# A change to a kernel

A Trainium2 kernel in raw Bass. Each change is traced through the code before it is run; then its result is given, and at the end why.

## The inputs

From the reference program:

~~~python
D_MODEL = 1024
BATCH = 1
SEQ = 512
DEPTH = 2
CTX_LEN = 256
GRID_W = 64
N_MIXERS = 3
EPS = 1e-6
ROPE_THETA = 10000.0
GLA_HEADS = 4
GLA_DK = D_MODEL // 2 // GLA_HEADS
GLA_DV = D_MODEL // GLA_HEADS
GLA_GATE_RANK = 16
GLA_TAU = 16.0
GLA_CHUNK = 64
DIFF_HD = 64
DIFF_HEADS = D_MODEL // (2 * DIFF_HD)
DIFF_QBLOCK = 128
SSD_DINNER = 2 * D_MODEL
SSD_HEADDIM = 64
SSD_HEADS = SSD_DINNER // SSD_HEADDIM
SSD_STATE = 128
SSD_GROUPS = 4
SSD_CONV = 5
SSD_CHUNK = 128
PEER_KEYS = 128
PEER_EXPERTS = PEER_KEYS * PEER_KEYS
PEER_HEADS = 8
PEER_DKEY = 256
PEER_TOPK = 16
PEER_CHUNK = 128
kernel_name = "hybrid_gla_diffattn_ssd_peer_dit"
~~~

The reference program's inputs, by name, type and shape:

~~~text
x: float32 [1, 512, 1024]
c: float32 [1, 1024]
ctx: float32 [1, 256, 1024]
c_ctx: float32 [1024]
norm1_g: float32 [2, 1024]
norm2_g: float32 [2, 1024]
w_mod: float32 [2, 1024, 6144]
b_mod: float32 [2, 6144]
peer_wq: float32 [2, 1024, 2048]
peer_subkeys: float32 [2, 2, 128, 128]
peer_u: float32 [2, 16384, 1024]
peer_v: float32 [2, 16384, 1024]
gla_w_in: float32 [1, 1024, 3104]
gla_w_alpha: float32 [1, 2, 16, 512]
gla_b_alpha: float32 [1, 2, 512]
gla_norm_g: float32 [1, 256]
gla_w_out: float32 [1, 1024, 1024]
diff_w_in: float32 [1, 1024, 3072]
diff_lambda: float32 [1, 4, 64]
diff_norm_g: float32 [1, 128]
diff_w_out: float32 [1, 1024, 1024]
ssd_w_in: float32 [0, 1024, 5184]
ssd_conv_w: float32 [0, 5, 3072]
ssd_conv_b: float32 [0, 3072]
ssd_dt_bias: float32 [0, 2, 32]
ssd_a_log: float32 [0, 2, 32]
ssd_d: float32 [0, 32]
ssd_norm_g: float32 [0, 2048]
ssd_w_out: float32 [0, 2048, 1024]
final_g: float32 [1024]
~~~

## The kernel

This version passes the check below. Parts that the changes do not touch are left out, as marked.

~~~python
import itertools
import math
from contextlib import ExitStack
import numpy as np
import concourse.bass as bass
from concourse import mybir
from concourse.alu_op_type import AluOpType as ALU
F32 = mybir.dt.float32
F32R = mybir.dt.float32r
U32 = mybir.dt.uint32
ACT = mybir.ActivationFunctionType
AX = mybir.AxisListType
ds = bass.ds
P = 128
D = 1024
C = D // P
NCTX = 256
# ... lines 18 to 29 left out
CTX_CHUNKS = NCTX // P
FORWARD = list(range(CHUNKS))
BACKWARD = list(range(CTX_CHUNKS))[::-1] + list(range(CTX_CHUNKS, CHUNKS))[::-1]
NMASK = 2 * LEVELS + 1
HD = 64
DIFF_HEADS = D // (2 * HD)
GRID_W = 64
LAMBDA_INIT = 0.8 - 0.6 * math.exp(-0.3 * 1)
HEADS = 8
# ... lines 39 to 44 stand in the diff
QUAD = 4
TURN_UNITS = 2 * KEYS // QUAD
TURN_MOD, TURN_GLA, TURN_ATT, TURN_OUT = 4, 12, 4, (16, 12)
OUT_SLOTS = 4
TG = 32
MIXER_ARENA = 40288
PART_ARENA = 4 * D
KEYS_AHEAD = 2 * C * P + 2 * P
BEST = T // P * 2 * HEADS * TOPK * 2
PEER_ARENA = MIXER_ARENA - (U_SLOTS + V_SLOTS) * D - PART_ARENA - BEST
LOWEST = -3.0e38
# ... lines 56 to 99 left out
class Chain:
    def __init__(self, sem):
        self.sem, self.base, self.n, self.turn = sem, 0, 0, None
    def loop(self, turn, per):
        self.turn, self.per = turn, per
    def inc(self, ins):
        ins.then_inc(self.sem, 1)
        self.n += 1
    def wait(self, engine):
        at = self.base + self.n
        engine.wait_ge(self.sem, at if self.turn is None else self.turn * self.per + at)
    def done(self, engine, ins):
        self.inc(ins)
        self.wait(engine)
# ... lines 114 to 117 left out
def build(nc, a, out):
    ctx = ExitStack()
    with ctx:
# ... lines 121 to 124 left out
        B = Names()
        B.a, B.out = a, out
        held, kept, B.used = {}, {}, []
# ... lines 128 to 132 left out
        def kept_sem(name):
            if name not in kept:
                kept[name] = sem(name)
            return kept[name]
        B.sem, B.kept = stage_sem, kept_sem
        B.u_in, B.v_in = ([sem(f"peer_{x}_row_in{s}") for s in range(n)] for x, n in (("u", U_SLOTS), ("v", V_SLOTS)))
        B.rows_before = 0
        B.u_rows = [nc.dram_tensor(f"u_rows{layer}", (KEYS * KEYS, D), F32, kind="Internal").ap() for layer in range(DEPTH)]
        B.ps = ctx.enter_context(nc.psum_tensor("ps", [P, 8, 512], F32))
        B.h = sb("hidden", C * T)[:, :].rearrange("p (c t) -> p c t", c=C)
        with nc.sbuf_tensor("mixer_in_parts", [P, C * T], F32R) as whole:
            B.x_r = whole[:, :].rearrange("p (c t) -> p c t", c=C)
        B.x = sb("mixer_in", C * T)[:, :].rearrange("p (c t) -> p c t", c=C)
        B.mod = sb("modulation", DEPTH * 6 * C * 2)[:, :].rearrange("p (l k c s) -> p l k c s", l=DEPTH, k=6, s=2)
        small = sb("small", 4 * C + C + 5 * 2)
        B.gains = small[:, 0:5 * C].rearrange("p (n c) -> p n c", n=5)
        B.mod_bias = sb("mod_bias", DEPTH * 6 * C)[:, :]
        B.cond = sb("cond", 2 * C)[:, :].rearrange("p (c s) -> p c s", s=2)
        B.ident = sb("identity", P)
        B.ones = sb("ones", P)
# ... lines 153 to 157 left out
        B.xr = sb("ffn_in_parts", 2 * C * T, F32R)[:, :].rearrange("p (s c t) -> p s c t", s=2, c=C)
        with nc.sbuf_tensor("spare_arena", [P, PART_ARENA], F32) as whole:
            B.spare_arena = whole
        B.part_arena = sb("part_arena", PART_ARENA, F32R)
        B.best = sb("best", BEST)
        with nc.sbuf_tensor("peer_part_arena", [P, PEER_ARENA], F32R) as whole:
            B.peer_arena_r = whole
        B.peer_arena = sb("peer_arena", PEER_ARENA)
        B.g_dram = nc.dram_tensor("gates", (T // TG, P, KEYS * TG), F32, kind="Internal").ap()
# ... lines 167 to 171 left out
        B.start_loads = [(B.h, a["hidden"]), (small[:, 0:5 * C], a["gains"]), (B.ident[:, :], a["ident"])]
        stages = [make(modulation)]
        for layer, segs in ((0, (CTX, LAT)), (1, (LAT,))):
# ... lines 175 to 224 left out
class Arena:
    def __init__(self, ap):
        self.ap, self.at = ap, 0
    def take(self, width, dt=None):
        v = self.ap[:, self.at:self.at + width]
        self.at += width
        return v if dt is None else v.bitcast(dt)
class ModTiles:
    def __init__(self, B, arenas, name, first, per, at):
        self.B, self.first, self.per = B, first, per
# ... lines 235 to 250 left out
    def add(self, dve, n, tiles):
        at = ds(self.first + n * tiles, tiles)
        dve.tensor_tensor(self.B.mod.rearrange("p l k c s -> p (l k c) s")[:, at, :], self.out[:, 0:tiles, :],
                          self.B.mod_bias[:, at].unsqueeze(2).to_broadcast([P, tiles, 2]), ALU.add).then_inc(self.added, 1)
class RowTurner:
    def __init__(self, B, layer, first, count, inside, outside):
        self.first, self.count, self.inside, self.outside = first, count, inside, outside
# ... lines 258 to 262 left out
    def load(self, queue, n):
        s = n % len(self.inside)
        quad, half = divmod(self.first + n, 2)
# ... lines 266 to 283 left out
    def follow(self, queue, n):
        quad, half = divmod(self.first + n, 2)
# ... lines 286 to 296 left out
def modulation(B):
    SIZES = (1, 1, 2, 4, 4, 4)
    FIRST = [sum(SIZES[:n]) for n in range(len(SIZES))]
    ar = Arena(B.mixer_arena)
# ... lines 301 to 306 left out
    def sync(sp):
# ... lines 308 to 313 left out
        for to, at in B.start_loads:
            sp.dma_start(to, at).then_inc(start_in, 16)
# ... lines 316 to 320 left out
    def tensor(pe):
        pe.wait_ge(cond_ready, 1)
        for m in range(2 * C):
            if m in FIRST:
                pe.wait_ge(w_in[FIRST.index(m)], 16)
# ... lines 326 to 339 left out
def norm(B, layer, gain, shift, scale, segs, split=0, ahead=None):
    dst = B.x
    ar = Arena(B.peer_arena if split else B.mixer_arena)
# ... lines 343 to 348 left out
    used, squared, root, chain_s, scaled, shifted, high, low, row_mm, row_ev = (
        B.sem(x) for x in ("used", "squared", "root", "chain", "scaled", "shifted", "high", "low", "row_mm", "row_ev"))
    rows_at = t0 + n - split * P
    def scalar(act):
# ... lines 353 to 355 left out
        act.wait_ge(chain_s, 2 if len(segs) == 1 else 3)
        act.activation(r[:, t0:t0 + n], ms[:, t0:t0 + n], ACT.Sqrt).then_inc(root, 1)
        if shift is not None:
            for c in range(C):
# ... lines 360 to 363 left out
                ins.then_inc(shifted, 1)
                if split:
                    act.wait_ge(shifted, c + 1)
                    act.copy(B.xr[:, 0, c, t0:t0 + n], dst[:, c, t0:t0 + n]).then_inc(high, 1)
    def tensor(pe):
        pe.sem_inc(used, 2)
# ... lines 370 to 375 left out
        if split:
            for c in range(C):
                pe.wait_ge(shifted, c + 1)
# ... lines 379 to 384 left out
    def vector(dve):
        chain = Chain(chain_s)
# ... lines 387 to 397 left out
        for c in range(C):
            for (s0, m, which) in segs:
                ins = dve.scalar_tensor_tensor(out=dst[:, c, s0:s0 + m], in0=B.h[:, c, s0:s0 + m],
# ... lines 401 to 403 left out
        if split:
            for c in range(C):
                dve.wait_ge(high, c + 1)
                dve.tensor_tensor(B.xr[:, 1, c, t0:t0 + n], dst[:, c, t0:t0 + n],
                                  B.xr[:, 0, c, t0:t0 + n].bitcast(F32), ALU.subtract).then_inc(low, 1)
                dve.wait_ge(low, c + 1)
# ... lines 410 to 412 left out
    def refined_reciprocal(dve, chain, r, ms, tmp):
        chain.wait(dve)
# ... lines 415 to 423 left out
def gla(B, project_ahead):
    H, DV2 = GLA_HEADS, GLA_DV // P
    ar = Arena(B.mixer_arena)
# ... lines 427 to 458 left out
    (const_in, w_in, wv_in, lo_mm, lo_ev, u_mm, u_ev, z_chain, z_act, la_ok, passed,
     eb_mm, eb_ok, kd_ok, kt_mm, kt_ok, st_mm, st_ok,
     ex_mm, ex_ok, rf_ok, rb_ok, sc_mm, sc_read, pt_ok, fkt_mm, fkt_ok, fst_mm, fst_ok,
     o_mm, o_ev, sq_ok, ms_mm, ms_ok, root_ok, silu_ok, head_ok, dve_chain) = (
        B.kept("gla_" + x) if x in ("const_in", "w_in", "wv_in") else B.sem(x) for x in names)
# ... lines 464 to 466 left out
    UNITS = [(K, CTX), (Z, (1, 0)), (Q, CTX), (Z, (1, 1)), (G0, CTX), (Z, (0, 0)), (G1, CTX), (Z, (0, 1)),
# ... lines 468 to 497 left out
    def ahead(sp):
# ... lines 499 to 543 left out
    def tensor(pe):
# ... lines 545 to 555 left out
        def unit(h, par, u, pieces=(0, 1)):
            what, part = UNITS[u]
# ... lines 558 to 578 left out
        def head(h, par, first, last):
# ... lines 580 to 618 left out
            for c in FORWARD:
# ... lines 620 to 646 left out
                for n in range(DV2):
                    half = slice(n * P, n * P + P)
# ... lines 649 to 657 left out
        for n, (s0, m, _) in enumerate((CTX, LAT)):
# ... lines 659 to 667 left out
    def scalar(act):
        def unit(h, par, u):
            what, part = UNITS[u]
            bank = unit_bank(par, u)
            act.wait_ge(u_mm, NU * h + u + 1)
            if what == Z:
                to = la[par][:, half_chunks(part)]
# ... lines 675 to 740 left out
        for n, (s0, m, _) in enumerate((CTX, LAT)):
# ... lines 742 to 748 left out
    def vector(dve):
        chain = Chain(dve_chain)
        def log_gates(h, par, u):
            dve.wait_ge(z_act, place(h, u))
            to = la[par][:, half_chunks(UNITS[u][1])]
            dve.scalar_tensor_tensor(out=to, in0=ps[:, unit_bank(par, u), 0:3 * P], scalar=0.0, in1=to,
                                     op0=ALU.min, op1=ALU.subtract).then_inc(la_ok, 1)
        def finish(h):
# ... lines 757 to 773 left out
            chain.wait(dve)
# ... lines 775 to 780 left out
        def head(h, par, first, last):
# ... lines 782 to 785 left out
            for s, c in enumerate(BACKWARD):
# ... lines 787 to 795 left out
                if s < NB:
                    dve.wait_ge(st_mm, NB * h + s + 1)
                    to = s_b[:, BACKWARD[s + 1], :]
                    if s == 0:
                        dve.tensor_copy(to, ps[:, 5, P:P + GLA_DV]).then_inc(st_ok, 1)
                    else:
                        dve.wait_ge(st_ok, NB * h + s)
                        dve.scalar_tensor_tensor(out=to, in0=s_b[:, c, :], scalar=e[:, 0:1],
                                                 in1=ps[:, 5, P:P + GLA_DV], op0=ALU.mult, op1=ALU.add).then_inc(st_ok, 1)
# ... lines 805 to 812 left out
            for c in FORWARD:
                here = slice(c * P, c * P + P)
# ... lines 815 to 824 left out
                dve.tensor_tensor(q_f, q[par][:, here], dec_f[:, TO_START * P:TO_START * P + P], ALU.mult).then_inc(rf_ok, 1)
# ... lines 826 to 829 left out
                if c < CHUNKS - 1:
                    dve.wait_ge(fst_mm, (CHUNKS - 1) * h + c + 1)
                    to = s_f[(c + 1) % 2]
                    if c == 0:
                        dve.tensor_copy(to, ps[:, 5, P:P + GLA_DV]).then_inc(fst_ok, 1)
                    else:
                        dve.wait_ge(fst_ok, (CHUNKS - 1) * h + c)
                        dve.scalar_tensor_tensor(out=to, in0=s_f[c % 2], scalar=dec_f[:, TO_START * P + P - 1:TO_START * P + P],
                                                 in1=ps[:, 5, P:P + GLA_DV], op0=ALU.mult, op1=ALU.add).then_inc(fst_ok, 1)
                dve.wait_ge(sc_read, CHUNKS * h + c + 1)
                dve.tensor_reduce(pT, masked.rearrange("p (n i) -> p i n", n=NMASK), AX.X, ALU.add).then_inc(pt_ok, 1)
# ... lines 841 to 848 left out
        for _ in finish(H - 1):
            pass
    def gpsimd(pool):
        def head(h, par, first, last):
            pool.wait_ge(u_ev, NP * h + QK_DONE)
            for c in FORWARD:
                here = slice(c * P, c * P + P)
                pool.wait_ge(ex_ok, 2 * CHUNKS * h + 2 * c + 2)
                for n in range(LEVELS):
                    at = dec_b[:, n * P:n * P + P]
                    pool.tensor_tensor(block(at, n, 0), block(q[par][:, here], n, 0), block(at, n, 0), ALU.mult)
                    ins = pool.tensor_tensor(block(at, n, 1), block(k[par][:, here], n, 1), block(at, n, 1), ALU.mult)
                ins.then_inc(rb_ok, 1)
        heads(pool, head)
    return {"ahead": ahead, "sync": sync, "tensor": tensor, "scalar": scalar, "vector": vector, "gpsimd": gpsimd}
def project_out(B, w_dram, t_first, layer, segs):
    ar = Arena(B.mixer_arena)
# ... lines 866 to 875 left out
    def ahead(sp, n):
# ... lines 877 to 895 left out
    def vector(dve):
        dve.sem_inc(added, 2)
        for n in range(C):
# ... lines 899 to 901 left out
            for (s0, m, which) in segs:
                h = B.h[:, n, s0:s0 + m]
                ins = dve.scalar_tensor_tensor(out=h, in0=B.ps[:, 2 * (n % 2) + which, 0:m],
                                               scalar=B.mod[:, layer, 2, n, which:which + 1], in1=h, op0=ALU.mult, op1=ALU.add)
            ins.then_inc(added, 1)
    return {"ahead": ahead, "sync": sync, "tensor": tensor, "vector": vector}
def attention(B, project_ahead):
    H, QT, KT = DIFF_HEADS, NLAT // P, T // P
    ar = Arena(B.mixer_arena)
# ... lines 911 to 925 left out
    (const_in, w_in0, w_in1, u_mm, u_ev, turn_mm, turn_read, cos_chain, qk_ok, s_mm, max_ok,
     exp_ok, p_ok, at_mm, at_ev, o_mm, o_ev, o_used, sq_ok, ms_mm, ms_ok, root_ok,
     lam_a, lam_b, lam_chain, soft_chain, finish_chain) = (
        B.kept("att_" + x) if x in ("const_in", "w_in0", "w_in1") else B.sem(x) for x in names)
# ... lines 930 to 948 left out
    def ahead(sp):
        weights(sp, 0)
        for to, name in ((cos, "cos"), (sin, "sin"), (swap, "swap"), (lam_in, "diff_lambda"), (ngain, "diff_norm_g")):
            sp.dma_start(to, B.a[name]).then_inc(const_in, 16)
# ... lines 953 to 972 left out
    def tensor(pe):
# ... lines 974 to 1008 left out
        def head(h, par, first, last):
# ... lines 1010 to 1017 left out
            if not first:
                pe.wait_ge(exp_ok, 2 * QT * h)
# ... lines 1020 to 1022 left out
            for t in range(QT):
# ... lines 1024 to 1026 left out
                if t + 1 < QT:
                    pe.wait_ge(exp_ok, 2 * QT * h + 2 * t + 2)
# ... lines 1029 to 1055 left out
    def scalar(act):
        def unit(n, par, u):
# ... lines 1058 to 1062 left out
            to = {Q: raw[0], KL: raw[1], KC: k[par][:, 0:NCTX], V0: v[par][:, 0:4, :].rearrange("p n v -> p (n v)"),
                  V1: v[par][:, 4:6, :].rearrange("p n v -> p (n v)")}[u]
            act.copy(to, ps[:, BANK[u], 0:NLAT if u in (Q, KL, V0) else NCTX]).then_inc(u_ev, 1)
# ... lines 1066 to 1068 left out
        def head(h, par, first, last):
            def exps(t):
                if t >= 2 or not first:
                    act.wait_ge(at_mm, QT * h + t - 1)
                for m in range(2):
                    act.wait_ge(max_ok, 2 * QT * h + 2 * t + m + 1)
                    act.activation(p[t % 2][m].rearrange("p (n k) -> p n k", n=2), ps[:, 2 * m:2 * m + 2, 0:384], ACT.Exp,
                                   bias=stat[t % 2][m][:, 1:2], scale=HD ** -0.5,
                                   accum_out=stat[t % 2][m][:, 2:3]).then_inc(exp_ok, 1)
# ... lines 1078 to 1106 left out
    def vector(dve):
        soft, fin, lam_steps = Chain(soft_chain), Chain(finish_chain), Chain(lam_chain)
        def unit(n, par, u):
# ... lines 1110 to 1117 left out
            to = q[par] if z == 0 else k[par][:, NCTX:]
            dve.tensor_tensor(to, raw[z], turned[z], ALU.add).then_inc(qk_ok, 1)
        def finish(h):
            fin.loop(h, 5)
            dve.wait_ge(ms_mm, h + 1)
            dve.tensor_scalar(ms, ps[:, 6, :], 1.0 / (2 * HD), EPS, ALU.mult, ALU.add).then_inc(ms_ok, 1)
# ... lines 1124 to 1137 left out
        def head(h, par, first, last):
# ... lines 1139 to 1148 left out
            for t in range(QT):
                s0, s1 = stat[t % 2]
                dve.wait_ge(exp_ok, 2 * QT * h + 2 * t + 2)
# ... lines 1152 to 1154 left out
                dve.scalar_tensor_tensor(out=p[t % 2][0], in0=p[t % 2][0], scalar=s0[:, 3:4], in1=p[t % 2][1],
                                         op0=ALU.mult, op1=ALU.add).then_inc(p_ok, 1)
# ... lines 1157 to 1170 left out
        dve.sem_inc(lam_a, 1)
        dve.wait_ge(lam_b, 1)
        lam_steps.done(dve, dve.tensor_tensor(lam[:, 4:5], lam[:, 3:4], lam[:, 2:3], ALU.subtract))
        lam_steps.done(dve, dve.tensor_scalar(lam[:, 4:5], lam[:, 4:5], -LAMBDA_INIT, None, ALU.add))
        lam_steps.done(dve, dve.tensor_scalar(ngain, ngain, 1.0 - LAMBDA_INIT, None, ALU.mult))
        prologue(unit)
        for n in range(BEFORE):
            turner.turn(dve, n)
        heads(dve, head)
        for _ in finish(H - 1):
            pass
    return {"ahead": ahead, "sync": sync, "tensor": tensor, "scalar": scalar, "vector": vector}
# ... lines 1183 to 1188 stand in the diff
    top, top_i = best_of(B, tiles)
    ar, parts = Arena(B.peer_arena), Arena(B.part_arena)
    w_raw = [ar.take(C * P) for _ in range(2)]
    keys = ar.take(2 * P).rearrange("p (z k) -> p z k", z=2)
    w = [parts.take(2 * C * P).rearrange("p (s c n) -> p s c n", s=2, c=C) for _ in range(2)]
    q = [ar.take(T) for _ in range(2)]
    rest = ar.take(tiles * P).rearrange("p (n k) -> p n k", n=tiles)
    found = ar.take(tiles * TOPK).rearrange("p (n k) -> p n k", n=tiles)
    found_i = ar.take(tiles * TOPK, U32).rearrange("p (n k) -> p n k", n=tiles)
    w_in, w_before = [B.kept(f"keys_w_in{s}") for s in range(2)], 16 * HEADS * layer
    names = ("const_in", "w_high", "w_split", "q_mm", "q_ev", "s_mm", "s_ev", "chain", "passed")
# ... lines 1200 to 1205 stand in the diff
        dve.sem_inc(passed, 1)
    def load(sp, j, z):
        sp.dma_start(w_raw[z], B.a["peer_wq"][layer, j].rearrange("p c n -> p (c n)")).then_inc(w_in[z], 16)
    def ahead(sp):
        sp.dma_start(keys, B.a["subkeys"][layer]).then_inc(const_in, 16)
        for z in range(2):
            load(sp, z, z)
    def sync(sp):
        for j in range(2, 2 * HEADS):
            sp.wait_ge(w_split, j + 1)
            load(sp, j, j % 2)
    def tensor(pe):
# ... lines 1218 to 1233 left out
        pe.sem_inc(q_mm, 2)
        pe.wait_ge(const_in, 16 * layer + 16)
# ... lines 1236 to 1244 left out
    def scalar(act):
        act.sem_inc(q_ev, 2)
# ... lines 1247 to 1250 left out
        def take(j, z):
            act.wait_ge(s_ev, j + 1)
            act.wait_ge(q_mm, j + 3)
            for (s0, m, which) in segs:
                ins = act.copy(q[z][:, s0 - t0:s0 - t0 + m], ps[:, Q_BANK[z] + which, 0:m])
            ins.then_inc(q_ev, 1)
# ... lines 1257 to 1262 left out
        for z in range(2):
            take(2 * HEADS - 2 + z, z)
    def gpsimd(pool):
        pool.sem_inc(w_split, 2)
        with pool.Fori(0, HEADS) as i:
            for z in range(2):
                pool.wait_ge(w_high, 2 * i + z + 1)
                pool.tensor_tensor(w[z][:, 1].rearrange("p c n -> p (c n)"), w_raw[z],
                                   w[z][:, 0].rearrange("p c n -> p (c n)").bitcast(F32), ALU.subtract).then_inc(w_split, 1)
    def vector(dve):
# ... lines 1273 to 1279 stand in the diff
                first = [found[:, t, 0:8] for t in range(tiles)]
                last = [found[:, t, 8:16] for t in range(tiles)]
                settle(dve)
                for t in range(tiles):
                    chain.inc(dve.max(first[t], scores[t]))
                chain.wait(dve)
                settle(dve)
                for t in range(tiles):
                    chain.inc(dve.max_index(found_i[:, t, 0:8], first[t], scores[t]))
                    chain.inc(dve.match_replace(rest[:, t, :], first[t], scores[t], LOWEST))
                chain.wait(dve)
                dve.sem_inc(s_ev, 1)
                for t in range(tiles):
                    chain.inc(dve.max(last[t], rest[:, t, :]))
                chain.wait(dve)
                settle(dve)
                for t in range(tiles):
                    chain.inc(dve.max_index(found_i[:, t, 8:16], last[t], rest[:, t, :]))
                chain.wait(dve)
# ... lines 1299 to 1304 stand in the diff
    t0, n_tok = segs[0][0], sum(seg[1] for seg in segs)
    tiles, ns = n_tok // P, SPARSE_TILES[layer]
    nd = tiles - ns
    dense_tok, rows_at = nd * P, t0 + nd * P
    steps = ns * PAIRS
    LOT, LOT_ACT = 8, 4
    LOTS, PER_TILE = P // LOT, PAIRS // GROUP
    BATCH = nd * LOTS
    BUFS = 5
    AHEAD = 6
# ... lines 1315 to 1322 stand in the diff
    score, act_out, share = ([ar.take(PAIRS) for _ in range(2)] for _ in range(3))
# ... lines 1324 to 1331 stand in the diff
    turned = ar.take(3 * P).rearrange("p (n t) -> p n t", n=3)
    at = ar.at
    out = [ar.take(KEYS * TG).rearrange("p (j t) -> p j t", j=KEYS) for _ in range(2)]
    row, col = ([ar.take(LOT * P).rearrange("p (t k) -> p t k", t=LOT) for _ in range(2)] for _ in range(2))
    apart = y_tok[0][:, 0:LOT_ACT * P].rearrange("p (t k) -> p t k", t=LOT_ACT)
    MOD = 6 * C
    mod = ModTiles(B, (ar, Arena(y_tok[1])), "mod", 6 * C, 1, ps[:, 5, 0:2 * MOD]) if layer == 0 else None
    ar.at = at
    u = [ar.take(C * P).rearrange("p (c i) -> p c i", c=C) for _ in range(BUFS)]
    v_space = [ar.take(D)] + [B.best[:, x * D:x * D + D] for x in range(3)] + [B.spare_arena[:, 3 * D:]]
    v = v_space[:BUFS]
    g = [ar.take(QUAD * dense_tok).rearrange("p (n j t) -> p n j t", j=QUAD, t=TG) for _ in range(2)]
    gelu, wt = ([ar.take(dense_tok) for _ in range(2)] for _ in range(2))
    parts = Arena(B.peer_arena_r)
    parts.at = ar.at
    u_high = [parts.take(C * P).rearrange("p (c i) -> p c i", c=C) for _ in range(2)]
    parts.at = at
    u_low = [parts.take(C * P).rearrange("p (c i) -> p c i", c=C) for _ in range(BUFS)]
    x_dense = B.x[:, :, t0:t0 + dense_tok]
    x_low = B.x_r[:, :, t0:t0 + dense_tok]
# ... lines 1352 to 1362 stand in the diff
    g_out, g_in = (g_out0, g_out1), (g_in0, g_in1)
    u_in, v_in = ([B.sem(f"{x}_in{s}") for s in range(BUFS)] for x in ("tile", "v"))
    u_row_in, v_row_in, before = B.u_in, B.v_in, B.rows_before
    B.rows_before += steps
    grid = [P, HEADS, TOPK, TOPK]
    u_table, v_table = B.u_rows[layer], B.a["peer_v"].rearrange("l e d -> (l e) d")
    v_dram = B.a["peer_v"][layer].rearrange("(i j) d -> i j d", j=KEYS)
    ORDER = [nd] + list(range(nd)) + list(range(nd + 1, tiles))
    BESIDE = [1] * (nd - 1) + [ns - 1]
# ... lines 1372 to 1374 left out
    def gate(n):
        x = chosen[2] if ORDER[n] < nd else weight[ORDER[n] - nd]
        return x.rearrange("p (h k) -> p h k", h=HEADS)
# ... lines 1378 to 1382 left out
    def back_at(s):
        if s == ns - 1:
            return range(0)
        first = 2 if s == 0 else next(j for j in range(KEYS) if (s + 1) * PER_TILE in groups_of(j)) + 3
        return range(first, first + 2)
    def sync(sp):
        sp.dma_start(iota, B.a["iota"]).then_inc(iota_in, 16)
# ... lines 1390 to 1398 left out
        for s in range(2):
            sp.wait_ge(g_out[s], 16 * (nd * P // TG // 2))
        if mod:
            sp.wait_ge(mod.used, 2 + MOD)
        sp.wait_ge(chosen_ok, tiles)
        for j in range(KEYS):
            if j % QUAD == 0:
                if j >= 2 * QUAD:
                    sp.wait_ge(wt_ok, j - QUAD)
                sp.dma_start(g[j // QUAD % 2].rearrange("p n j t -> p n (j t)"),
                             B.g_dram[0:nd * P // TG, :, j * TG:(j + QUAD) * TG].rearrange("n i k -> i n k")
                             ).then_inc(g_in[j // QUAD % 2], 16)
            if j >= BUFS:
                sp.wait_ge(s_mm, j - BUFS + 1)
            sp.dma_start(u[j % BUFS].rearrange("p c i -> p (c i)"), B.a["peer_u"][layer, j].rearrange("p c i -> p (c i)")
                         ).then_inc(u_in[j % BUFS], 16)
            if j >= BUFS:
                sp.wait_ge(y_mm, j - BUFS + 1)
            sp.dma_start(v[j % BUFS], v_dram[:, j, :]).then_inc(v_in[j % BUFS], 16)
    def gpsimd(pool):
# ... lines 1419 to 1425 stand in the diff
                                    bass.IndirectOffsetOnAxis(u_index[s][:, m:m + 1], 0)).then_inc(u_row_in[k % U_SLOTS], 16)
            if k >= V_SLOTS:
                if k - V_SLOTS < PAIRS:
                    pool.wait_ge(s0_mm, k - V_SLOTS + 1)
                else:
                    pool.wait_ge(y_ok, k - V_SLOTS + 1 - PAIRS)
            pool.indirect_dma_start(v_ring[:, k % V_SLOTS, :], None, v_table,
                                    bass.IndirectOffsetOnAxis(v_index[s][:, m:m + 1], 0)).then_inc(v_row_in[k % V_SLOTS], 16)
    def tensor(pe):
        def spread(a):
            for m in range(GROUP * a, GROUP * a + GROUP):
                pe.wait_ge(diag_ok, m + 1)
# ... lines 1438 to 1441 left out
                mm.then_inc(s0_mm, 1)
        def turn(n):
            pe.wait_ge(chosen_ok, n + 2)
# ... lines 1445 to 1447 left out
        def lot(n):
# ... lines 1449 to 1451 left out
            for half in range(2):
                pe.wait_ge(g_ev, 2 * n + half + 1)
# ... lines 1454 to 1474 left out
        def back(n, rows, first):
            if n >= 2:
                pe.wait_ge(added, 4 * first + C * (n - 1))
# ... lines 1478 to 1481 left out
        if mod:
            pe.sem_inc(mod.used, 2)
# ... lines 1484 to 1499 left out
        pe.wait_ge(s0_ev, 1)
        pe.wait_ge(g_ev, 2 * BATCH + 2)
        for j in range(KEYS):
            if j + 1 < KEYS:
                scores(j + 1)
            for s in range(ns - 1):
                if j in back_at(s):
                    if s == 0:
                        pe.wait_ge(s0_ev, 1)
                    else:
                        pe.wait_ge(y_ok, s * PAIRS)
# ... lines 1511 to 1519 left out
        for n in range(nd):
            pe.wait_ge(y_ev, nd if n else 1)
            back(n, y_dense[n], backs)
        pe.wait_ge(y_ok, (ns - 1) * PAIRS)
        back(nd, y_tok[(ns - 1) % 2], backs)
    def scalar(act):
        def exp(n):
            act.wait_ge(shifted, n + 1)
            x = gate(n).rearrange("p h k -> p (h k)")
            act.activation(x, x, ACT.Exp).then_inc(exp_ok, 1)
        def gelus(a):
            s, m = divmod(GROUP * a, PAIRS)
            act.wait_ge(score_ok, GROUP * a + GROUP)
            act.activation(act_out[s % 2][:, m:m + GROUP], score[s % 2][:, m:m + GROUP], ACT.Gelu).then_inc(gelu_ok, 1)
        def rows(n):
            some = row[n % 2][:, 0:LOT_ACT]
# ... lines 1536 to 1544 left out
            act.activation(some, apart, ACT.Relu, scale=-1.0, bias=1.0).then_inc(row_act_ok, 1)
        def take(n):
            lots = TG // LOT
            to, at = out[n // lots % 2], n % lots * LOT
            if n % lots == 0 and n // lots >= 2:
                act.wait_ge(g_out[n // lots % 2], 16 * (n // lots // 2))
            for half in range(2):
                act.wait_ge(g_mm, 2 * n + half + 1)
                act.copy(to[:, :, at + 4 * half:at + 4 * half + 4].rearrange("p j t -> p t j"),
                         ps[:, half, :].rearrange("p (t j) -> p t j", t=4)).then_inc(g_ev, 1)
# ... lines 1555 to 1559 left out
        act.sem_inc(g_ev, 2)
        act.sem_inc(row_act_ok, 1)
        act.wait_ge(iota_in, 16)
# ... lines 1563 to 1578 left out
        act.wait_ge(chosen_ok, tiles)
# ... lines 1580 to 1583 left out
        act.wait_ge(s0_mm, PAIRS)
        act.copy(y_tok[0], ps[:, 2:4, :].rearrange("p b n -> p (b n)")).then_inc(s0_ev, 1)
        for j in range(KEYS):
# ... lines 1587 to 1589 left out
            if j >= 2:
                act.wait_ge(wt_ok, j - 1)
            act.activation(gelu[j % 2], ps[:, 6, 0:dense_tok], ACT.Gelu).then_inc(act_ok, 1)
            if j + 2 < KEYS:
                round_u(j + 2)
        act.wait_ge(y_mm, KEYS)
        for n in range(nd):
            act.copy(y_dense[n], ps[:, 2 * n:2 * n + 2, :].rearrange("p b n -> p (b n)")).then_inc(y_ev, 1)
    def vector(dve):
# ... lines 1599 to 1610 stand in the diff
                chain.inc(dve.max(best[:, h, 0:8], cand[0][:, h, :]))
            chain.wait(dve)
            yield
            settle()
# ... lines 1615 to 1621 stand in the diff
            for h in range(HEADS):
                chain.inc(dve.max(best[:, h, 8:16], cand[1][:, h, :]))
            chain.wait(dve)
            yield
# ... lines 1626 to 1670 stand in the diff
            chain.done(dve, dve.tensor_tensor(gate(n), gate(n), inv.unsqueeze(2).to_broadcast([P, HEADS, TOPK]), ALU.mult))
            dve.sem_inc(chosen_ok, 1)
        def products(a):
            for k in range(GROUP * a, GROUP * a + GROUP):
                s, m = divmod(k, PAIRS)
                dve.wait_ge(u_row_in[k % U_SLOTS], 16 * ((before + k) // U_SLOTS) + 16)
                rows = u_ring[:, k % U_SLOTS, :].rearrange("p (c d) -> p c d", c=C)
                dve.scalar_tensor_tensor(out=rows, in0=rows, scalar=1.0, in1=B.x[:, :, rows_at + s * P:rows_at + s * P + P],
                                         op0=ALU.mult, op1=ALU.mult, accum_out=score[s % 2][:, m:m + 1]).then_inc(score_ok, 1)
        def diagonals(a):
            dve.wait_ge(gelu_ok, a + 1)
            for m in range(GROUP * a, GROUP * a + GROUP):
                if m >= V_SLOTS:
                    dve.wait_ge(s0_mm, m - V_SLOTS + 1)
                dve.tensor_scalar(diag[m % V_SLOTS], B.ident[:, :], act_out[0][:, m:m + 1], weight[0][:, m:m + 1],
                                  ALU.mult, ALU.mult).then_inc(diag_ok, 1)
        def spread(a):
            s, m = divmod(GROUP * a, PAIRS)
            cols = slice(m, m + GROUP)
            dve.wait_ge(gelu_ok, a + 1)
            dve.tensor_tensor(share[s % 2][:, cols], act_out[s % 2][:, cols], weight[s][:, cols], ALU.mult).then_inc(share_ok, 1)
            dve.wait_ge(share_ok, a + 1 - PER_TILE)
            for k in range(GROUP * a, GROUP * a + GROUP):
                m = k % PAIRS
                to, rows, w = y_tok[s % 2], v_ring[:, k % V_SLOTS, :], share[s % 2][:, m:m + 1]
                dve.wait_ge(v_row_in[k % V_SLOTS], 16 * ((before + k) // V_SLOTS) + 16)
                if m == 0:
                    if s >= 2:
                        dve.wait_ge(back_mm, 2 * (s - 1))
                    dve.tensor_scalar(to, rows, w, None, ALU.mult).then_inc(y_ok, 1)
                else:
                    dve.wait_ge(y_ok, k - PAIRS)
                    dve.scalar_tensor_tensor(out=to, in0=rows, scalar=w, in1=to, op0=ALU.mult, op1=ALU.add).then_inc(y_ok, 1)
        def lot(n):
# ... lines 1705 to 1711 left out
            dve.tensor_tensor(row[n % 2][:, LOT_ACT:], iota.unsqueeze(1).to_broadcast([P, LOT - LOT_ACT, P]),
                              turned[:, 0, at + LOT_ACT:at + LOT].unsqueeze(2).to_broadcast([P, LOT - LOT_ACT, P]),
                              ALU.is_equal).then_inc(row_ok, 1)
        def split_u(j):
            dve.wait_ge(u_rounded, j + 1)
            dve.tensor_tensor(u_low[j % BUFS], u[j % BUFS], u_high[j % 2].bitcast(F32), ALU.subtract).then_inc(u_split, 1)
        def add_back(tile, c, x):
            here = B.h[:, c, t0 + tile * P:t0 + tile * P + P]
            dve.scalar_tensor_tensor(out=here, in0=x, scalar=B.mod[:, layer, 5, c, which(tile):which(tile) + 1], in1=here,
                                     op0=ALU.mult, op1=ALU.add).then_inc(added, 1)
        if mod:
            dve.sem_inc(mod.added, 1)
        dve.wait_ge(iota_in, 16)
        for _ in choose(0):
# ... lines 1726 to 1732 stand in the diff
                ahead += 1
        assert ahead == AHEAD
        for n in range(nd):
            dve.wait_ge(choice_mm, n + 1)
            dve.tensor_copy(turned, ps[:, 4, 0:3 * P].rearrange("p (n t) -> p n t", n=3)).then_inc(choice_ev, 1)
            dve.wait_ge(choice_ev, n + 1)
            beside = itertools.chain(*(choose(n + 2 + x) for x in range(BESIDE[n])))
            for x in range(LOTS):
                lot(n * LOTS + x)
# ... lines 1742 to 1754 left out
        dve.tensor_tensor(x_low, x_dense, x_high.bitcast(F32), ALU.subtract).then_inc(x_split, 1)
# ... lines 1756 to 1838 left out
~~~

## The check

Each version is built for the chip and then run in the instruction-level simulator with its race detector on. The run must end, and the outputs must be finite and agree with the reference within bounds. A version can fail by a data race, a semaphore race, a deadlock, NaN or inf, wrong values, a read of memory that it has not written, or a refusal by the build. The simulator fills memory that was never written with NaN and refuses most reads of bytes that still belong to an earlier tile.

## Change 1, to the kernel above

~~~diff
--- before.py
+++ after.py
@@ -39,6 +39,8 @@
 KEYS = 128
 TOPK = 16
 PAIRS = HEADS * TOPK
+CAND = 10 * 8
+SEARCHED = (2, 0)
 U_SLOTS, V_SLOTS = 4, 8
 SPARSE_TILES = (3, 2)
 GROUP = 2
@@ -1183,6 +1185,18 @@
 def best_of(B, tiles):
     n = tiles * 2 * HEADS * TOPK
     return [B.best[:, s * n:s * n + n].rearrange("p (n h z k) -> p n h z k", n=tiles, h=HEADS, z=2) for s in range(2)]
+def kept_best(B):
+    ar = Arena(B.peer_arena)
+    ar.at = PEER_ARENA - 4 * PAIRS
+    return [[ar.take(PAIRS, dt).rearrange("p (h k) -> p h k", h=HEADS) for _ in range(2)] for dt in (None, U32)]
+def pairs_that_may_win(a, b, to):
+    c, n = list(to.shape[:-1]), len(to.shape) - 1
+    at = (slice(None),) * n
+    return [(to[at + (slice(0, 16),)], a[at + (slice(0, 1),)].to_broadcast(c + [TOPK]), b),
+            (to[at + (slice(16, 72),)].rearrange("p (r k) -> p r k" if n == 1 else "p h (r k) -> p h r k", r=7),
+             a[at + (slice(1, 8),)].unsqueeze(n + 1).to_broadcast(c + [7, 8]),
+             b[at + (slice(0, 8),)].unsqueeze(n).to_broadcast(c + [7, 8])),
+            (to[at + (slice(72, 80),)], a[at + (slice(8, 16),)], b[at + (slice(0, 1),)].to_broadcast(c + [8]))]
 def product_keys(B, layer, segs):
     t0, n_tok = segs[0][0], sum(seg[1] for seg in segs)
     tiles = n_tok // P
@@ -1200,6 +1214,10 @@
     const_in, w_high, w_split, q_mm, q_ev, s_mm, s_ev, chain_s, passed = (
         B.kept("keys_const_in") if x == "const_in" else B.sem(x) for x in names)
     ps = B.ps
+    ahead_tiles = [tiles - SPARSE_TILES[layer], 0][:SEARCHED[layer]]
+    cand = [[ar.take(CAND) for _ in range(2)] for _ in ahead_tiles]
+    won, won_j = ([ar.take(TOPK, dt) for _ in ahead_tiles] for dt in (None, U32))
+    best, best_j = kept_best(B)
     PASSES = ((0, 0), (0, 1), (1, 0))
     Q_BANK = (0, 6)
     def settle(dve):
@@ -1273,7 +1291,7 @@
         chain = Chain(chain_s)
         dve.sem_inc(s_ev, 2)
         with dve.Fori(0, HEADS) as i:
-            chain.loop(i, 2 * (5 * tiles + 2))
+            chain.loop(i, 2 * (5 * tiles + 2) + 10 * len(ahead_tiles))
             for z in range(2):
                 dve.wait_ge(s_mm, 2 * i + z + 1)
                 scores = [ps[:, 2 + 2 * z + t // 4, t % 4 * P:t % 4 * P + P] for t in range(tiles)]
@@ -1299,6 +1317,36 @@
                 chain.inc(dve.tensor_scalar(top[:, :, ds(i, 1), z, :].squeeze(2), found, 0.0, None, ALU.add))
                 chain.inc(dve.tensor_scalar(top_i[:, :, ds(i, 1), z, :].squeeze(2), found_i, 0.0, None, ALU.add))
                 chain.wait(dve)
+            if ahead_tiles:
+                settle(dve)
+                low, high = ([x[:, 8 * half:8 * half + 8] for x in won] for half in range(2))
+                low_j, high_j = ([x[:, 8 * half:8 * half + 8] for x in won_j] for half in range(2))
+                for x, tile in enumerate(ahead_tiles):
+                    a, b = (top[:, tile, ds(i, 1), z, :].squeeze(1) for z in range(2))
+                    for to, one, other in pairs_that_may_win(a, b, cand[x][0]):
+                        chain.inc(dve.tensor_tensor(to, one, other, ALU.add))
+                chain.wait(dve)
+                settle(dve)
+                for x in range(len(ahead_tiles)):
+                    chain.inc(dve.max(low[x], cand[x][0]))
+                chain.wait(dve)
+                settle(dve)
+                for x in range(len(ahead_tiles)):
+                    chain.inc(dve.max_index(low_j[x], low[x], cand[x][0]))
+                    chain.inc(dve.match_replace(cand[x][1], low[x], cand[x][0], LOWEST))
+                chain.wait(dve)
+                settle(dve)
+                for x in range(len(ahead_tiles)):
+                    chain.inc(dve.max(high[x], cand[x][1]))
+                chain.wait(dve)
+                settle(dve)
+                for x in range(len(ahead_tiles)):
+                    chain.inc(dve.max_index(high_j[x], high[x], cand[x][1]))
+                chain.wait(dve)
+                settle(dve)
+                for x in range(len(ahead_tiles)):
+                    chain.inc(dve.tensor_scalar(best[x][:, ds(i, 1), :].squeeze(1), won[x], 0.0, None, ALU.add))
+                    chain.inc(dve.tensor_scalar(best_j[x][:, ds(i, 1), :].squeeze(1), won_j[x], 0, None, ALU.bitwise_or))
         chain.end(HEADS)
     return {"ahead": ahead, "sync": sync, "tensor": tensor, "scalar": scalar, "gpsimd": gpsimd, "vector": vector}
 def peer(B, layer, segs):
@@ -1315,8 +1363,9 @@
     top, top_i = best_of(B, tiles)
     u_ring, v_ring, ps = B.u_ring, B.v_ring, B.ps
     ar, spare = Arena(B.peer_arena), Arena(B.spare_arena)
-    cand = [spare.take(HEADS * 256).rearrange("p (h k) -> p h k", h=HEADS) for _ in range(2)]
-    eq = [x.rearrange("p h (k a) -> p h k a", a=TOPK) for x in cand]
+    cand_space = [spare.take(PAIRS * TOPK) for _ in range(2)]
+    cand = [x[:, 0:HEADS * CAND].rearrange("p (h k) -> p h k", h=HEADS) for x in cand_space]
+    eq = [x.rearrange("p (h k a) -> p h k a", h=HEADS, a=TOPK) for x in cand_space]
     digit_u, bits = [ar.take(PAIRS, U32) for _ in range(2)], [ar.take(PAIRS, U32) for _ in range(4)]
     u_index, v_index = ([ar.take(PAIRS, U32) for _ in range(ns)] for _ in range(2))
     weight = [ar.take(PAIRS) for _ in range(ns)]
@@ -1324,8 +1373,7 @@
     diag = [ar.take(P) for _ in range(V_SLOTS)]
     y_tok = [ar.take(D) for _ in range(2)]
     base, iota = ar.take(PAIRS), ar.take(P)
-    best = ar.take(PAIRS).rearrange("p (h k) -> p h k", h=HEADS)
-    best_j = ar.take(PAIRS, U32).rearrange("p (h k) -> p h k", h=HEADS)
+    kept, kept_j = kept_best(B)
     digit = [ar.take(PAIRS) for _ in range(2)]
     chosen = [ar.take(PAIRS) for _ in range(3)]
     total, inv = ar.take(HEADS), ar.take(HEADS)
@@ -1352,11 +1400,11 @@
     x_high = B.part_arena[:, 0:C * dense_tok].rearrange("p (c t) -> p c t", c=C)
     PASSES = ((u_high, x_high), (u_high, x_low), (u_low, x_high))
     y_dense = [u[n].rearrange("p c i -> p (c i)") for n in range(nd)]
-    names = ("iota_in", "shifted", "exp_ok", "chosen_ok", "chain", "passed", "score_ok", "gelu_ok", "diag_ok", "s0_mm", "s0_ev",
+    names = ("iota_in", "index_ok", "shifted", "exp_ok", "chosen_ok", "chain", "passed", "score_ok", "gelu_ok", "diag_ok", "s0_mm", "s0_ev",
              "share_ok", "y_ok", "choice_mm", "choice_ev", "row_ok", "row_act_ok", "apart_ok", "col_ok", "g_mm", "g_ev",
              "g_out0", "g_out1", "g_in0", "g_in1",
              "s_mm", "act_ok", "wt_ok", "y_mm", "x_split", "u_rounded", "u_split", "back_mm", "added", "y_ev")
-    (iota_in, shifted, exp_ok, chosen_ok, chain_s, passed, score_ok, gelu_ok, diag_ok, s0_mm, s0_ev,
+    (iota_in, index_ok, shifted, exp_ok, chosen_ok, chain_s, passed, score_ok, gelu_ok, diag_ok, s0_mm, s0_ev,
      share_ok, y_ok, choice_mm, choice_ev, row_ok, row_act_ok, apart_ok, col_ok, g_mm, g_ev,
      g_out0, g_out1, g_in0, g_in1,
      s_mm, act_ok, wt_ok, y_mm, x_split, u_rounded, u_split, back_mm, added, y_ev) = (B.sem(x) for x in names)
@@ -1419,7 +1467,9 @@
         for k in range(steps):
             s, m = divmod(k, PAIRS)
             if m == 0:
-                pool.wait_ge(chosen_ok, ORDER.index(nd + s) + 1)
+                pool.wait_ge(index_ok, s + 2 if s else 1)
+            elif k == PAIRS // 2:
+                pool.wait_ge(index_ok, 2)
             if k >= U_SLOTS:
                 pool.wait_ge(score_ok, k - U_SLOTS + 1)
             pool.indirect_dma_start(u_ring[:, k % U_SLOTS, :], None, u_table,
@@ -1599,12 +1649,11 @@
         chain = Chain(chain_s)
         def settle():
             dve.sem_inc(passed, 1)
-        def choose(n):
-            tile = ORDER[n]
-            here, here_i = (x[:, tile] for x in (top, top_i))
-            chain.done(dve, dve.tensor_tensor(
-                cand[0].rearrange("p h (a b) -> p h a b", a=TOPK), here[:, :, 0, :].unsqueeze(3).to_broadcast(grid),
-                here[:, :, 1, :].unsqueeze(2).to_broadcast(grid), ALU.add))
+        def search(n):
+            here, best, best_j = top[:, ORDER[n]], kept[n % 2], kept_j[n % 2]
+            for to, a, b in pairs_that_may_win(here[:, :, 0, :], here[:, :, 1, :], cand[0]):
+                chain.inc(dve.tensor_tensor(to, a, b, ALU.add))
+            chain.wait(dve)
             yield
             settle()
             for h in range(HEADS):
@@ -1615,7 +1664,7 @@
             for h in range(HEADS):
                 chain.inc(dve.max_index(best_j[:, h, 0:8], best[:, h, 0:8], cand[0][:, h, :]))
                 chain.inc(dve.match_replace(cand[1][:, h, :], best[:, h, 0:8], cand[0][:, h, :], LOWEST))
-                if h % 2:
+                if h % 4 == 3:
                     chain.wait(dve)
                     yield
                     settle()
@@ -1626,45 +1675,70 @@
             settle()
             for h in range(HEADS):
                 chain.inc(dve.max_index(best_j[:, h, 8:16], best[:, h, 8:16], cand[1][:, h, :]))
-            chain.inc(dve.tensor_tensor(gate(n), best, best[:, :, 0:1].to_broadcast([P, HEADS, TOPK]), ALU.subtract))
             chain.wait(dve)
-            dve.sem_inc(shifted, 1)
             yield
-            jj = best_j.rearrange("p h k -> p (h k)")
-            chain.inc(dve.tensor_scalar(digit_u[0], jj, 4, None, ALU.logical_shift_right))
-            chain.inc(dve.tensor_scalar(digit_u[1], jj, TOPK - 1, None, ALU.bitwise_and))
+            settle()
+        def decode(n, part, parts):
+            here_i = top_i[:, ORDER[n]]
+            some, some_h = (slice(x * part // parts, x * (part + 1) // parts) for x in (PAIRS, HEADS))
+            jj = kept_j[n % 2].rearrange("p h k -> p (h k)")[:, some]
+            r_u, c_u, r, c, nine, eight = (x[:, some] for x in (*digit_u, *digit, *chosen[0:2]))
+            wide = [P, PAIRS // parts, TOPK]
+            chain.inc(dve.tensor_scalar(r_u, jj, 3, None, ALU.logical_shift_right))
+            chain.inc(dve.tensor_scalar(c_u, jj, 7, None, ALU.bitwise_and))
             chain.wait(dve)
-            for z in range(2):
-                chain.inc(dve.tensor_copy(digit[z], digit_u[z]))
+            chain.inc(dve.tensor_copy(r, r_u))
+            chain.inc(dve.tensor_copy(c, c_u))
             chain.wait(dve)
-            for z in range(2):
+            chain.inc(dve.scalar_tensor_tensor(out=nine, in0=r, scalar=9.0, in1=c, op0=ALU.is_equal, op1=ALU.mult))
+            chain.inc(dve.tensor_scalar(eight, r, 1.0, 8.0, ALU.is_equal, ALU.mult))
+            chain.wait(dve)
+            chain.inc(dve.scalar_tensor_tensor(out=r, in0=r, scalar=1.0, in1=nine, op0=ALU.max, op1=ALU.add))
+            chain.done(dve, dve.tensor_tensor(c, c, nine, ALU.subtract))
+            chain.inc(dve.tensor_tensor(c, c, eight, ALU.add))
+            chain.wait(dve)
+            for z, x in enumerate((r, c)):
                 chain.inc(dve.tensor_tensor(
-                    eq[z].rearrange("p h k a -> p (h k) a"), digit[z].unsqueeze(2).to_broadcast([P, PAIRS, TOPK]),
-                    iota[:, 0:TOPK].unsqueeze(1).to_broadcast([P, PAIRS, TOPK]), ALU.is_equal))
+                    eq[z][:, some_h].rearrange("p h k a -> p (h k) a"), x.unsqueeze(2).to_broadcast(wide),
+                    iota[:, 1 - z:TOPK + 1 - z].unsqueeze(1).to_broadcast(wide), ALU.is_equal))
                 yield
             chain.wait(dve)
             for z in range(2):
-                chain.inc(dve.tensor_tensor(eq[z], eq[z], here_i[:, :, z, :].unsqueeze(2).to_broadcast(grid), ALU.mult))
+                chain.inc(dve.tensor_tensor(eq[z][:, some_h], eq[z][:, some_h], here_i[:, some_h, z, :].unsqueeze(2).to_broadcast(
+                    [P, HEADS // parts, TOPK, TOPK]), ALU.mult))
                 yield
             chain.wait(dve)
             for z in range(2):
-                chain.inc(dve.tensor_reduce(chosen[z], eq[z].rearrange("p h k a -> p (h k) a"), AX.X, ALU.add))
+                chain.inc(dve.tensor_reduce(chosen[z][:, some], eq[z][:, some_h].rearrange("p h k a -> p (h k) a"), AX.X, ALU.add))
                 yield
-            if tile >= nd:
-                s = tile - nd
+            if ORDER[n] >= nd:
+                s = ORDER[n] - nd
+                to_v, to_u = v_index[s][:, some], u_index[s][:, some]
+                b0, b1, b2, b3 = (x[:, some] for x in bits)
                 chain.wait(dve)
-                chain.done(dve, dve.tensor_scalar(base, chosen[0], float(KEYS), float(layer * KEYS * KEYS), ALU.mult, ALU.add))
-                chain.done(dve, dve.tensor_tensor(v_index[s], base, chosen[1], ALU.add))
-                for to, first, by, then, mask in ((0, ALU.bitwise_and, 0x7C, ALU.logical_shift_left, 7),
-                                                  (1, ALU.logical_shift_right, 5, ALU.bitwise_and, 0x180),
-                                                  (2, ALU.bitwise_and, 3, ALU.logical_shift_left, 5),
-                                                  (3, ALU.logical_shift_right, 7, ALU.bitwise_and, 31)):
-                    chain.inc(dve.tensor_scalar(bits[to], v_index[s], by, mask, first, then))
+                chain.done(dve, dve.tensor_scalar(base[:, some], chosen[0][:, some], float(KEYS), float(layer * KEYS * KEYS),
+                                                  ALU.mult, ALU.add))
+                chain.done(dve, dve.tensor_tensor(to_v, base[:, some], chosen[1][:, some], ALU.add))
+                for to, first, by, then, mask in ((b0, ALU.bitwise_and, 0x7C, ALU.logical_shift_left, 7),
+                                                  (b1, ALU.logical_shift_right, 5, ALU.bitwise_and, 0x180),
+                                                  (b2, ALU.bitwise_and, 3, ALU.logical_shift_left, 5),
+                                                  (b3, ALU.logical_shift_right, 7, ALU.bitwise_and, 31)):
+                    chain.inc(dve.tensor_scalar(to, to_v, by, mask, first, then))
                 chain.wait(dve)
-                chain.inc(dve.tensor_tensor(bits[0], bits[0], bits[1], ALU.bitwise_or))
-                chain.done(dve, dve.tensor_tensor(bits[2], bits[2], bits[3], ALU.bitwise_or))
-                chain.inc(dve.tensor_tensor(u_index[s], bits[0], bits[2], ALU.bitwise_or))
+                chain.inc(dve.tensor_tensor(b0, b0, b1, ALU.bitwise_or))
+                chain.done(dve, dve.tensor_tensor(b2, b2, b3, ALU.bitwise_or))
+                chain.done(dve, dve.tensor_tensor(to_u, b0, b2, ALU.bitwise_or))
+                dve.sem_inc(index_ok, 1)
                 yield
+        def choose(n):
+            best = kept[n % 2]
+            if n >= SEARCHED[layer]:
+                yield from search(n)
+            chain.done(dve, dve.tensor_tensor(gate(n), best, best[:, :, 0:1].to_broadcast([P, HEADS, TOPK]), ALU.subtract))
+            dve.sem_inc(shifted, 1)
+            parts = 2 if n == 0 else 1
+            for part in range(parts):
+                yield from decode(n, part, parts)
             dve.wait_ge(exp_ok, n + 1)
             chain.done(dve, dve.tensor_reduce(total, gate(n), AX.X, ALU.add))
             chain.done(dve, dve.reciprocal(inv, total))
@@ -1726,7 +1800,7 @@
             pass
         ahead = 0
         for piece, _ in enumerate(choose(1)):
-            if piece % 2 and ahead < AHEAD:
+            if (piece % 2 or SEARCHED[layer]) and ahead < AHEAD:
                 products(ahead)
                 if ahead:
                     diagonals(ahead - 1)
~~~

### Trace

1. Hunks in order.
- Constants: `CAND = 80` and `SEARCHED = (2, 0)`.
- New helpers: `kept_best` (last 4*PAIRS words of `B.peer_arena`) and `pairs_that_may_win` (three sums into an 80-wide list).
- `product_keys`: takes `cand`, `won`, `won_j`, and `kept_best` views. The chain's per-turn count grows by `10 * len(ahead_tiles)`, and a search block follows the z loop.
- `peer` space: `cand` narrows to 80 per head, with `eq` over the same `cand_space`. `best` and `best_j` leave the `ar` sequence and become `kept`, `kept_j`.
- `peer` semaphores: adds `index_ok`. `gpsimd` waits on it instead of `chosen_ok`.
- `choose` splits into `search`, `decode` and the remainder. The driver loop of `choose(1)` takes every piece when `SEARCHED[layer]` is nonzero.

2. Is the 80-wide list sufficient and decoded correctly? A pair (r,c) of sorted lists can be in the top 16 only if (r+1)(c+1) <= 16. Row 0 needs 16 columns, row 1 needs 8, rows 2 to 7 at most 5, and rows 8 to 15 one. The list has 16 + 7*8 + 8 = 80, so all are covered.
- Index 5: r=0, c=5, max gives 1, and `iota[1:17]` matches entry 0.
- Index 13: r=1, c=5, `eight`=8, so c=13 and row 0.
- Index 16: r=2, matched at row 1.
- Index 75: r=9, c=3, `nine`=3, r=12 gives row 11, c=0, which is position 3 of the last eight.

The decode is right at both ends.

3. Does the chain count match? Per searched tile: 3 adds, `max`, `max_index`, `match_replace`, `max`, `max_index`, and two `tensor_scalar`, which is 10. This equals `10 * len(ahead_tiles)`. The two last copies are not waited on inside the turn, but the next turn's waits count them through `turn * per`, before `won` is rewritten. `chain.end(HEADS)` is called, with its body left out. Layer 1 has an empty list and adds 0.

4. `ORDER = [nd] + list(range(nd)) + ...`, so choices 0 and 1 are tiles `nd` and 0. `ahead_tiles = [tiles - 3, 0]` is the same pair, and `kept[n % 2]` uses the same order. The tile-to-slot pairing closes.

5. Are the `index_ok` waits met? Choice 0 decodes in two parts, giving 1 and 2. Sparse tile s=1 gives 3 and s=2 gives 4. `pool` waits 1 at k=0, 2 at k=64, 3 at s=1 and 4 at s=2. Part 0 fills columns 0 to 63, exactly the rows gathered before k=64. The increment follows `chain.done` on `to_u`, so the DVE data has landed: the Trainium skill's Vector page says the DRAIN alone does not make a same-engine read safe, and here a semaphore wait stands.

6. Does the assertion `ahead == AHEAD` hold? Layer 0, choice 1: `decode` of a dense tile yields 2+2+2 = 6 pieces, all taken, so `ahead` is 6. Layer 1: `search` yields after the adds, the first max, twice in the replace loop, the second max and the second index, which is 6. `decode` gives 6 more, and odd pieces out of 12 are 6. It holds.

7. Scratch: `nine` and `eight` live in `chosen[0:2]`, which PE reads in `turn`. The beside choices run only after `dve.wait_ge(choice_mm, n + 1)`, so PE has finished with the earlier content. This closes. `cand_space` is used by DVE alone under `chain` waits.

8. Space at the end of `peer_arena`. BEST = 6*2*8*16*2 = 3072. PEER_ARENA = 40288 - 12288 - 4096 - 3072 = 20832 words. `ar.at = PEER_ARENA - 4 * PAIRS` starts `kept[0]` at 20320. In `product_keys`, the `ar` takes are 2048 + 256 + 1536 + 768 + 192 + 320 + 64 = 5184, far below.

9. In `peer`, layer 0 (ns=3, nd=3):
- `digit_u`, `bits` 768; `u_index`, `v_index` 768; `weight` 384; `score`, `act_out`, `share` 768: 2688.
- `diag` 1024 gives 3712; `y_tok` 2048 gives 5760; `base`, `iota` 256 gives 6016.
- `digit` 256 gives 6272; `chosen` 384 gives 6656; `total`, `inv` 16 gives 6672; `turned` 384 gives 7056 = `at`.
- `out` 2*4096 gives 15248; `row`, `col` 4*1024 gives 19344.

Then `mod = ModTiles(B, (ar, Arena(y_tok[1])), "mod", 6 * C, 1, ...)` takes its tile space from `ar`, still at 19344. Only 976 words remain before 20320.

10. How much does `ModTiles` take? Its body is left out. The tile is one 128-column block of the modulation matrix (`per` = 1, MOD = 48 tiles over 6*C blocks) with a contraction of D = 1024, so C*P = 1024 fp32 words per partition. The second arena `y_tok[1]` holds exactly 1024. With that width the first slot spans 19344 to 20368, overlapping `kept[0]` words 0 to 47, which are heads 0, 1 and 2. Before the change the same sum was 19600 + 1024 = 20624, under 20832, with nothing kept above. Removing 256 words and reserving 512 leaves it 48 short. `Arena.take` only slices and has no check against the reserved end.

11. The second layout from `ar.at = at`: `u` 5120 gives 12176, `v` 1024 gives 13200, `g` 3072 gives 16272, `gelu` and `wt` 1536 give 17808, `u_high` 2048 gives 19856. This stays under 20320, so only the `mod` slot meets `kept[0]`.

12. Is there any order between the two users? `kept[0]` is read by `choose(0)`, then rewritten by `search(2)` and `search(4)`, which run in `beside` while the lots go on (`BESIDE` = [1, 1, 2]). The modulation tiles also belong to that span: `sp.wait_ge(mod.used, 2 + MOD)` only ends them before the `u` loads, MOD = 48 = BATCH, and `pe.sem_inc(mod.used, 2)` marks both slots free at the start. The printed slot guard is `mod.used`, counted by PE; nothing printed ties it to DVE's reads or writes of `kept`. So a DMA write into words 20320 to 20367, and PE's read of them, meet DVE's `max` writes and gate reads unordered. The loads themselves are in the left-out lines.

13. Weighing: the search, decode, counts and index waits close. The remaining fault is the 48-word overlap of layer 0's first modulation tile with `kept[0]`. It depends on the unseen tile width, which the geometry fixes at 1024 almost surely. The values would also be spoiled, both in gates and in layer 1's modulation, but the race detector meets the unordered DMA and DVE accesses first. The forecast is a data race.

Verdict before the run: it fails with a data race (chance of passing: 17 in 100).

### Result

The version failed with a data race.

~~~text
RaceCondition: Single-core race (core 0)
READ(peer_arena) without proper synchronization with prior op WRITE(peer_arena) that updates mod_w_in0 to 16, but this READ only waited on mod_w_in0 >= 0 since its last clear or decrement (256 increments before that are not counted). The prior op is SDMA packets on HWDGE queue of SP (qSPDynamicHW) engines 0,1,2,3,4,5,6,7,8,9,10,11,12,13,14,15 (#565 on engine 0).
Prior Instruction I-909 :  SP DMACopy wait:S[mod_w_used]>=1 out=[dt.float32@peer_arena_set+19344:[[20832, 128], [1, 1024]]] in=[dt.float32@in_w_mod_set+6291456:[[1024, 128], [1, 1024]]] queue=qSPDynamicHW mode=Copy oob_is_err=True cce_op=AluOpType.bypass single_packet=False ant_dge_precooked=True  update:S[mod_w_in0]+=16
Current Instruction I-19739 : DVE TensorTensor wait:S[iota_in]>=16 out=[dt.float32@peer_arena_set+1536:[[20832, 128], [1, 128]]] in=[dt.float32@peer_arena_set+20320:[[20832, 128], [1, 128]], dt.float32@peer_arena_set+20320:[[20832, 128], [16, 8], [0, 16]]] op=AluOpType.subtract  update:S[chain]++1
~~~

## Trying a fix

Steps 9 to 12 found this fault. The DMA `I-909`, counted by `mod_w_in0`, writes `peer_arena` words 19344 to 20367; the subtract `I-19739` reads `kept[0]` from 20320. A repair can free 48 words before the slot; `base` can share `digit[0]`, dead by then.

~~~diff
--- before.py
+++ after.py
@@ -1373,7 +1373,8 @@
     diag = [ar.take(P) for _ in range(V_SLOTS)]
     y_tok = [ar.take(D) for _ in range(2)]
-    base, iota = ar.take(PAIRS), ar.take(P)
+    iota = ar.take(P)
     kept, kept_j = kept_best(B)
     digit = [ar.take(PAIRS) for _ in range(2)]
+    base = digit[0]
     chosen = [ar.take(PAIRS) for _ in range(3)]
     total, inv = ar.take(HEADS), ar.take(HEADS)
~~~

The modulation slot moves down 128 words to 19216 to 20239, 80 words below `kept[0]`. The second layout ends at 19728. `decode` writes `base` only after chain waits that follow the last read of `digit[0]`, and `to_v` is waited on before the next write. The remaining risks are an unprinted use of `base` and the last copies into `kept_best`, whose completion likely rests on the end of the stage. Chance of passing: 85 in 100.

The patched version passed the check.

The run confirms that sharing `digit[0]` removes the race; the patched version was not run on a chip. It is a cure: the tile and `kept[0]` no longer share bytes, and no wait is added. It gives up only the separate `base` buffer. That no left-out line uses `base`, and how the stage end covers the last copies into `kept_best`, remain readings of lines left out. `Arena.take` still checks nothing.

## Why change 1 failed

The rule, from code and message, is that a write by a DMA on SP's queue and another engine's read of the same bytes need a semaphore wait between them, or the bytes must be disjoint. Before the change `best` and `best_j` were taken in sequence, below the tile, so no take could reach them. On a chip the DMA may overwrite winners before they are read (not run).

The trace in hindsight. Steps 8 to 10 decided it, and their sums hold. Step 10's width was inferred, as the `ModTiles` body is left out; the `[1, 1024]` of the message settles it.

Step 7 is false in "`cand_space` is used by DVE alone". The two views fill all 4096 words of `B.spare_arena`, and `v_space` ends with `B.spare_arena[:, 3 * D:]`, which is `v[4]`: SP writes it by DMA. The order there comes from `sp.wait_ge(chosen_ok, tiles)`.

Step 12's "nothing printed ties it" is borne out. It lists "`max` writes and gate reads"; the reported pair is the gate read of `choose(0)`, ahead of any search in `peer`.

To carry over. When a change moves buffers from an arena's running sequence to a fixed place at its end so that they live across stages, add up the takes of each stage that runs while they live, helper tiles included, and hold the highest end against that fixed start; the slicing arena here checks nothing.
